# A layer step with attention, spatial gating and a squared-ReLU feed-forward

A Trainium2 kernel in Tile, and a series of changes to it. Each change is traced through the code, then its result is given.

Every large product but the first streams weight pieces into `w_raw`; the first takes them from the `w_first` tiles. `halves` splits each piece into a rounded part and a rest on the scalar and vector engines, and the tensor engine adds three products per piece in PSUM. Attention, most norms and the transposes and matmuls of the spatial gating unit are small functions that `products` calls between its pieces through `between_pieces`; `tc.issue_after` then keeps the following matmuls behind them. Large tiles rotate through six slots of tag `"B"`: the `w_first` tiles, `kvx`, `kzv`, `qT`, `ao`, `gv`, `AH`, `AL`, `vnat`, `SH`, `SL` and then the `FH` and `FL` tiles. Dependencies between engines come from the tracked tile accesses, while `tc.issue_after` only adds placement on one engine.

## The inputs

The reference program's inputs, by name, type and shape:

~~~text
x_prompt: float32 [1, 256, 2048]
x_sample: float32 [1, 64, 2048]
cache_attn_k: float32 [1, 1, 128, 2, 64]
cache_attn_v: float32 [1, 1, 128, 2, 64]
rel_bias_table: float32 [32, 16]
ln_mix_g: float32 [1, 2048]
w_in: float32 [1, 2048, 3328]
q_norm_g: float32 [1, 64]
k_norm_g: float32 [1, 64]
attn_sinks: float32 [1, 2, 8]
sgu_norm_g: float32 [1, 1024]
sgu_w: float32 [1, 8, 128, 128]
sgu_b: float32 [1, 8, 128]
out_norm_attn_g: float32 [1, 1024]
out_norm_sgu_g: float32 [1, 1024]
w_out: float32 [1, 2048, 2048]
ln_ffn_g: float32 [1, 2048]
w_ffn_up: float32 [1, 2048, 8192]
w_ffn_down: float32 [1, 8192, 2048]
~~~

## The kernel

This version passes the check below.

~~~python
from contextlib import ExitStack, nullcontext
import concourse.bass as bass
import concourse.tile as tile
from concourse import mybir
from concourse._compat import with_exitstack
from concourse.masks import make_identity
F32 = mybir.dt.float32
F32R = mybir.dt.float32r
I32 = mybir.dt.int32
AF = mybir.ActivationFunctionType
ALU = mybir.AluOpType
AX = mybir.AxisListType
P = 128
T = 320
TP = 384
TT = [(0, 128), (128, 128), (256, 64)]
DM = 2048
KT = DM // P
DFF = 8192
FB = 16
EPS = 1e-6
GELU_A = 0.044715
GELU_S = 0.7978845608028654
HD = 64
@with_exitstack
def hymba_step_kernel(ctx: ExitStack, tc: tile.TileContext, i, o):
    nc = tc.nc
    const = ctx.enter_context(tc.tile_pool(name="const", bufs=1))
    actp = ctx.enter_context(tc.tile_pool(name="actp", bufs=2))
    wp = ctx.enter_context(tc.tile_pool(name="wp", bufs=3))
    sm = ctx.enter_context(tc.tile_pool(name="sm", bufs=2))
    phase1 = ExitStack()
    at = phase1.enter_context(tc.tile_pool(name="at", bufs=2))
    dram = ctx.enter_context(tc.tile_pool(name="dram", bufs=1, space=bass.MemoryType.DRAM))
    ps_acc = ctx.enter_context(tc.tile_pool(name="ps_acc", bufs=2, space=bass.MemoryType.PSUM))
    ps_sc = ctx.enter_context(tc.tile_pool(name="ps_sc", bufs=1, space=bass.MemoryType.PSUM))
    ps_m = ctx.enter_context(tc.tile_pool(name="ps_m", bufs=2, space=bass.MemoryType.PSUM))
    def misc():
        return ps_m.tile([P, 512], F32, name="misc", tag="misc")
    def big(name):
        return actp.tile([P, KT, T], F32R, name=name, tag="A", bufs=2)
    def blk(name, shape, dt=F32):
        return actp.tile(shape, dt, name=name, tag="B", bufs=6)
    xv = i["xT"].rearrange("(kt p) t -> p kt t", p=P)
    xT = const.tile([P, KT, T], F32, name="xT")
    cols = const.tile([P, 58], F32, name="cols")
    g_mix, g_ffn = cols[:, 0:16], cols[:, 16:32]
    g_oa, g_os = cols[:, 32:40], cols[:, 40:48]
    g_q, g_k = cols[:, 48:49], cols[:, 49:50]
    g_sv = cols[:, 50:58]
    tab = const.tile([32, 16], F32, name="tab")
    oneh = sm.tile([32, 255], F32, name="oneh", tag="w1", bufs=3)
    nc.scalar.dma_start(out=cols, in_=i["cols"])
    nc.gpsimd.dma_start(out=oneh, in_=i["onehot"])
    nc.gpsimd.dma_start(out=tab, in_=i["table"])
    ident = const.tile([P, P], F32, name="ident")
    make_identity(nc, ident)
    nhalf = const.tile([P, 16], F32, name="nhalf")
    nc.vector.memset(nhalf, -0.5)
    warm = const.tile([P, 1], F32, name="warm")
    nc.scalar.activation(out=warm, in_=nhalf[:, 0:1], func=AF.Exp)
    idle = sm.tile([P, T], F32, name="idle", tag="w1", bufs=3)
    nc.vector.memset(idle, 0.0)
    warm_ps = misc()
    for _ in range(3):
        nc.tensor.matmul(out=warm_ps[:, 0:256], lhsT=idle[:, 0:128], rhs=idle[:, 0:256], start=True, stop=True)
    inv_1k = const.tile([P, 1], F32, name="inv_1k")
    nc.vector.memset(inv_1k, 1.0 / 1024)
    mean_dm = const.tile([P, P], F32R, name="mean_dm")
    nc.gpsimd.memset(mean_dm.bitcast(F32), 1.0 / DM)
    mean_1k = const.tile([P, P], F32R, name="mean_1k")
    nc.gpsimd.memset(mean_1k.bitcast(F32), 1.0 / 1024)
    mean_hd = const.tile([P, P], F32R, name="mean_hd")
    nc.gpsimd.memset(mean_hd.bitcast(F32), 0.0)
    for h in range(2):
        nc.gpsimd.memset(mean_hd[h * HD:(h + 1) * HD, h * HD:(h + 1) * HD].bitcast(F32), 1.0 / HD)
    hone = const.tile([P, 2], F32, name="hone")
    nc.vector.memset(hone, 0.0)
    nc.vector.memset(hone[0:HD, 0:1], 1.0)
    nc.vector.memset(hone[HD:P, 1:2], 1.0)
    loads, between, steps, narrow, carry = [], [], [], [], []
    def load(out, in_):
        for o_, i_ in [(out, in_)] + [between.pop(0) for _ in range(min(4, len(between)))]:
            with tc.issue_after(loads[-1].ins) if loads else nullcontext():
                loads.append(nc.sync.dma_start(out=o_, in_=i_))
    def halves(raw, hi, lo, pinned=False):
        pin = tc.keep_in_program_order if pinned else lambda ins: ins
        return (pin(nc.scalar.activation(out=hi, in_=raw, func=AF.Copy)).ins,
                pin(nc.vector.tensor_tensor(out=lo, in0=raw, in1=hi.bitcast(F32), op=ALU.subtract)).ins)
    def w_tiles():
        return (wp.tile([P, 4, 256], F32R, name="w_hi", tag="w_hi", bufs=3),
                wp.tile([P, 4, 256], F32R, name="w_lo", tag="w_lo", bufs=3))
    def products(w, k0, nk, c0, ps, rh, rl, deep=None, between_pieces={}):
        wv = w.rearrange("(kt p) n -> p kt n", p=P)
        behind = carry.pop() if carry else None
        steps.clear()
        for a in range(0, nk, 4):
            raw = (deep or wp).tile([P, 4, 256], F32, name="w_raw", tag="w_raw")
            hi, lo = w_tiles()
            load(raw, wv[:, k0 + a:k0 + a + 4, c0:c0 + 256])
            high, low = halves(raw, hi, lo)
            tail = isinstance(ps, list) and a + 4 == nk
            for k, g in [(k, g) for g in range(2) for k in range(4)] if tail else [(k, g) for k in range(4) for g in range(2)]:
                kk = a + k
                for x, (w_, r_) in enumerate(((hi, rh), (hi, rl), (lo, rh))):
                    out = ps[g][:, 0:T] if isinstance(ps, list) else ps[:, g, 0:T]
                    with tc.issue_after(behind) if behind else nullcontext():
                        mm = nc.tensor.matmul(out=out, lhsT=w_[:, k, g * P:(g + 1) * P], rhs=r_(kk),
                                              start=(kk == 0 and x == 0), stop=(kk == nk - 1 and x == 2))
            steps.append((high, low, mm.ins))
            if a // 4 in between_pieces:
                with tc.issue_after(mm.ins):
                    between_pieces[a // 4]()
                    behind = narrow[-1]
                if a + 4 == nk:
                    carry.append(behind)
    def sums(name):
        return sm.tile([P, T], F32, name=name, tag="ssq", bufs=2)
    def acc_tile():
        return ps_acc.tile([P, 2, 512], F32, name="acc", tag="acc")
    def product(w, k0, nk, c0, rh, rl, deep=None, apart=False, **kw):
        ps = [misc(), misc()] if apart else acc_tile()
        products(w, k0, nk, c0, ps, rh, rl, deep=deep, **kw)
        return ps
    def rstd_rows(sq, weight, eps):
        st = misc()
        for t in range(3):
            mm = nc.tensor.matmul(out=st[:, t:t + 1], lhsT=sq[:, t * P:(t + 1) * P], rhs=weight, start=True, stop=True)
        narrow.append(mm.ins)
        r = sm.tile([P, 3], F32, name="r_rows", tag="r_rows")
        nc.vector.tensor_scalar(out=r, in0=st[:, 0:3], scalar1=eps, scalar2=None, op0=ALU.add)
        rs = sm.tile([P, 3], F32, name="rs_rows", tag="rs_rows")
        nc.gpsimd.tensor_tensor(out=rs, in0=r, in1=nhalf[:, 0:3], op=ALU.pow)
        return rs
    def rstd(acc, mean, eps, out):
        hl = sm.tile([P, 2, T], F32R, name="n_hl", tag="w2", bufs=4)
        hi, lo = hl[:, 0], hl[:, 1]
        nc.scalar.activation(out=hi, in_=acc, func=AF.Copy)
        nc.vector.tensor_tensor(out=lo, in0=acc, in1=hi.bitcast(F32), op=ALU.subtract)
        ps = misc()
        nc.tensor.matmul(out=ps[:, 0:T], lhsT=mean, rhs=hi, start=True, stop=False)
        narrow.append(nc.tensor.matmul(out=ps[:, 0:T], lhsT=mean, rhs=lo, start=False, stop=True).ins)
        xt = sm.tile([P, 2, T], F32, name="n_xt", tag="w2", bufs=4)
        x, t = xt[:, 0], xt[:, 1]
        nc.vector.tensor_scalar(out=x, in0=ps[:, 0:T], scalar1=eps, scalar2=3e38, op0=ALU.add, op1=ALU.min)
        nc.vector.tensor_scalar(out=out.bitcast(I32), in0=x.bitcast(I32), scalar1=-0.5, scalar2=float(0x5F3759DF),
                                op0=ALU.mult, op1=ALU.add)
        for _ in range(3):
            nc.vector.tensor_tensor(out=t, in0=out, in1=out, op=ALU.mult)
            nc.vector.scalar_tensor_tensor(out=t, in0=t, scalar=-0.5, in1=x, op0=ALU.mult, op1=ALU.mult)
            nc.vector.scalar_tensor_tensor(out=out, in0=t, scalar=1.5, in1=out, op0=ALU.add, op1=ALU.mult)
        return out
    def spread(rs, out):
        bc = misc()
        for t, (t0, n) in enumerate(TT):
            mm = nc.tensor.matmul(out=bc[:, t0:t0 + n], lhsT=rs[:, t:t + 1].to_broadcast([P, P]),
                                  rhs=ident[:, 0:n], start=True, stop=True)
        narrow.append(mm.ins)
        nc.vector.tensor_copy(out=out, in_=bc[:, 0:T])
        return out
    def rstd_b(name):
        return sm.tile([P, T], F32, name=name, tag="rstd_b", bufs=2)
    def split(src, g, hi, lo, pinned=False):
        pin = tc.keep_in_program_order if pinned else lambda ins: ins
        pin(nc.scalar.activation(out=hi, in_=src, func=AF.Copy, scale=g))
        pin(nc.vector.scalar_tensor_tensor(out=lo, in0=src, scalar=g, in1=hi.bitcast(F32), op0=ALU.mult,
                                           op1=ALU.subtract))
    XH, XL = big("XH"), big("XL")
    xh, xl = (lambda k: XH[:, k]), (lambda k: XL[:, k])
    w_in = i["w_in"]
    qT = blk("qT", [P, 5, 8, 64])
    ao = blk("ao", [P, 8, T])
    kv_ps = acc_tile()
    q0_ps = ps_sc.tile([P, 2, 512], F32, name="q0_ps", tag="s_ps")
    wv = w_in.rearrange("(kt p) n -> p kt n", p=P)
    for a, n in [(a, 1) for a in range(8)] + [(a, 2) for a in range(8, KT, 2)]:
        if a % 4 == 0:
            ahead = blk("w_first", [P, 2, 4, 256])
        raw = ahead[:, :, a % 4:a % 4 + n]
        load(xT[:, a:a + n], xv[:, a:a + n])
        for k in range(n if a else 0):
            load(raw[:, :, k], wv[:, a + k, 0:2048].rearrange("p (j c) -> p j c", j=2)[:, :, 0:256])
        for k in range(a, a + n):
            split(xT[:, k], g_mix[:, k:k + 1], XH[:, k], XL[:, k], pinned=True)
        hi, lo = [t.rearrange("p (j k) c -> p j k c", j=2)[:, :, 0:n] for t in w_tiles()]
        if a:
            high, low = halves(raw, hi, lo, pinned=True)
        else:
            for j in range(2):
                load(raw[:, j, 0], wv[:, 0, j * 1024:j * 1024 + 256])
                high, low = halves(raw[:, j, 0], hi[:, j, 0], lo[:, j, 0], pinned=True)
        for x, (w_, r_) in enumerate(((hi, xh), (hi, xl), (lo, xh))):
            for j, k, g in [(j, k, g) for j in range(2) for k in range(n) for g in range(2)]:
                ps = q0_ps if j == 0 else kv_ps
                mm = nc.tensor.matmul(out=ps[:, g, 0:T], lhsT=w_[:, j, k, g * P:(g + 1) * P], rhs=r_(a + k),
                                      start=(a + k == 0 and x == 0), stop=(a + k == KT - 1 and x == 2))
        steps.append((high, low, mm.ins))
        if a == 5:
            b_ps = misc()
            with tc.issue_after(mm.ins):
                nc.tensor.matmul(out=b_ps[0:16, 0:255], lhsT=tab, rhs=oneh, start=True, stop=True)
        if a == 7:
            b_row = sm.tile([16, 255], F32, name="b_row", tag="w1", bufs=3)
            with tc.issue_after(low):
                nc.vector.tensor_copy(out=b_row, in_=b_ps[0:16, 0:255])
            b_dram = dram.tile([16, 15, 255], F32, name="b_dram")
            nc.gpsimd.dma_start(out=b_dram, in_=b_row[:, None, :].to_broadcast([16, 15, 255]))
    kvx = blk("kvx", [P, 768])
    kn = kvx[:, 0:448]
    vT = kvx[:, 448:768]
    nc.sync.dma_start(out=kn[:, 256:384], in_=i["ckT"])
    kzv = blk("kzv", [P, 1664])
    kz = kzv[:, 0:896].rearrange("p (h k) -> p h k", h=2)
    vz = kzv[:, 896:1664].rearrange("p (x h d) -> p x h d", x=6, h=2)
    cv = i["cv"].rearrange("k (h d) -> k h d", h=2)
    vC = vz[:, 5]
    nc.gpsimd.dma_start(out=vC[0:96], in_=cv[0:96])
    sinks = at.tile([P, 8], F32, name="sinks", bufs=1)
    nc.sync.dma_start(out=sinks, in_=i["sinks"])
    sgb = at.tile([P, 8, P], F32, name="sgb", bufs=1)
    wsT = at.tile([P, 8, P], F32, name="wsT", bufs=1)
    bias = at.tile([P, 2, 4, 192], F32, name="bias", bufs=1)
    HS = 15 * 255
    for hh in range(2):
        for p in range(2):
            for j in range(4):
                src = bass.AP(tensor=b_dram.tensor, offset=b_dram.offset + (4 * j + 2 * hh + p) * HS + 63,
                              ap=[[247, 8], [254, 8], [1, 192]])
                between.append((bias[hh * HD:(hh + 1) * HD, p, j], src))
    between.append((sgb.rearrange("p g i -> p (g i)"), i["sgu_b"].to_broadcast([P, 1024])))
    between.append((wsT, i["sgu_wT"]))
    ssq2 = sm.tile([P, 2, T], F32, name="ssq2", tag="w2", bufs=4)
    for k in range(0, KT, 2):
        sq = sm.tile([P, 2, T], F32, name="sq2", tag="w2", bufs=4) if k else ssq2
        with tc.issue_after(steps[min(8 + k // 2, 11)][0]):
            nc.scalar.activation(out=sq, in_=xT[:, k:k + 2], func=AF.Square)
        if k:
            nc.vector.tensor_tensor(out=ssq2, in0=ssq2, in1=sq, op=ALU.add)
    ssq = sums("ssq")
    nc.vector.tensor_tensor(out=ssq, in0=ssq2[:, 0], in1=ssq2[:, 1], op=ALU.add)
    rk, rx = rstd_b("rk"), rstd_b("rx")
    rq = at.tile([P, 4, 10], F32, name="rq", bufs=1)
    def evict_q(g, q_ps):
        qg = qT[:, :, 2 * g:2 * g + 2]
        nc.vector.tensor_tensor(out=qg.rearrange("p b a t -> p a b t"),
                                in0=q_ps[:, :, 0:T].rearrange("p a (b t) -> p a b t", b=5),
                                in1=rx.rearrange("p (b t) -> p b t", b=5)[:, None].to_broadcast([P, 2, 5, 64]),
                                op=ALU.mult)
        sq = sm.tile([P, 5, 2, 64], F32, name="qsq", tag="w2", bufs=4)
        nc.scalar.activation(out=sq, in_=qg, func=AF.Square)
        return sq
    def norm_q(g, sq):
        st = misc()
        for b in range(5):
            mm = nc.tensor.matmul(out=st[:, 2 * b:2 * b + 2], lhsT=sq[:, b].rearrange("p a t -> p (a t)"), rhs=hone,
                                  start=True, stop=True)
        narrow.append(mm.ins)
        r = at.tile([P, 10], F32, name="r_q", tag="r_q")
        nc.vector.tensor_scalar(out=r, in0=st[:, 0:10], scalar1=HD * EPS, scalar2=None, op0=ALU.add)
        nc.gpsimd.tensor_tensor(out=rq[:, g], in0=r, in1=nhalf[:, 0:10], op=ALU.pow)
    vn = {}
    def values():
        for x, (t0, n) in enumerate(((0, 128), (96, 96), (64, 96), (160, 96), (224, 96))):
            vps = misc()
            narrow.append(nc.tensor.transpose(out=vps[0:n, 0:P], in_=vT[:, t0:t0 + n], identity=ident).ins)
            vn[t0] = vz[:, x]
            nc.vector.tensor_copy(out=vn[t0][0:n], in_=vps[0:n, 0:P].rearrange("k (h d) -> k h d", h=2))
    q1_ps = product(w_in, 0, KT, 256, xh, xl, between_pieces={0: lambda: rstd(ssq, mean_dm, EPS, rx)})
    zk = sm.tile([P, T], F32, name="zk", tag="w2", bufs=4)
    nc.vector.tensor_tensor(out=zk, in0=kv_ps[:, 0, 0:T], in1=rx, op=ALU.mult)
    nc.vector.tensor_tensor(out=vT, in0=kv_ps[:, 1, 0:T], in1=rx, op=ALU.mult)
    ksq = sums("ksq")
    nc.scalar.activation(out=ksq, in_=zk, func=AF.Square)
    q0_sq = evict_q(0, q0_ps)
    q1_sq = []
    def first_norms():
        rstd(ksq, mean_hd, EPS, rk)
        norm_q(0, q0_sq)
        q1_sq.append(evict_q(1, q1_ps))
    def keys():
        for dst, c in ((kn[:, 0:256], slice(0, 256)), (kn[:, 384:448], slice(256, 320))):
            nc.vector.scalar_tensor_tensor(out=dst, in0=zk[:, c], scalar=g_k, in1=rk[:, c], op0=ALU.mult, op1=ALU.mult)
        for h in range(2):
            hs = slice(h * HD, (h + 1) * HD)
            nc.vector.tensor_scalar(out=kz[hs, h], in0=kn[hs], scalar1=g_q[hs], scalar2=None, op0=ALU.mult)
        nc.gpsimd.dma_start(out=kz[HD:P, 0], in_=kz[0:HD, 0])
        nc.gpsimd.dma_start(out=kz[0:HD, 1], in_=kz[HD:P, 1])
        nc.gpsimd.dma_start(out=o["kpT"], in_=kn[:, 128:256])
        nc.gpsimd.dma_start(out=o["ksT"], in_=kn[:, 384:448])
        nc.gpsimd.dma_start(out=o["vpT"], in_=vT[:, 128:256])
        nc.gpsimd.dma_start(out=o["vsT"], in_=vT[:, 256:320])
        values()
    q2_ps = product(w_in, 0, KT, 512, xh, xl,
                    between_pieces={0: first_norms, 1: lambda: norm_q(1, q1_sq[0]), 2: keys})
    nc.gpsimd.dma_start(out=vn[224][0:32], in_=cv[96:P])
    q2_sq = evict_q(2, q2_ps)
    blocks = [
        (0, 0, 64, 128, [(vn[0], 128)]),
        (64, 0, 128, 64, [(vn[0], 128)]),
        (128, 0, 192, 0, [(vn[0], 96), (vn[96], 96)]),
        (192, 64, 192, 0, [(vn[64], 96), (vn[160], 96)]),
        (256, 256, 192, 0, [(vC, 96), (vn[224], 96)]),
    ]
    sinks_pj = sinks.rearrange("x (p j) -> x p j", p=2)
    units = [(b, kv) for kv in range(2) for b in range(5)]
    probs, turned = {}, {}
    def scores(u):
        blk_, kv = units[u]
        q0, k0, nk, b0, parts = blocks[blk_]
        js = slice(2 * kv, 2 * kv + 2)
        s_ps = ps_sc.tile([P, 2, 512], F32, name="s_ps", tag="s_ps")
        for j in range(2):
            a = 2 * (2 * kv + j)
            for p in range(2):
                hs = slice(p * HD, (p + 1) * HD)
                mm = nc.tensor.matmul(out=s_ps[:, p, j * nk:(j + 1) * nk],
                                      lhsT=qT[hs, blk_, a:a + 2].rearrange("p a t -> p (a t)"),
                                      rhs=kz[hs, kv, k0:k0 + nk], start=True, stop=True)
        narrow.append(mm.ins)
        s = at.tile([P, 2, 2, 192], F32, name="s", tag="s", bufs=2)
        if nk < P:
            nc.gpsimd.memset(s[:, :, :, nk:P], 0.0)
        for p in range(2):
            for j in range(2):
                c = 2 * blk_ + p
                nc.vector.scalar_tensor_tensor(out=s[:, p, j, 0:nk], in0=s_ps[:, p, j * nk:(j + 1) * nk],
                                               scalar=rq[:, 2 * kv + j, c:c + 1],
                                               in1=bias[:, p, 2 * kv + j, b0:b0 + nk], op0=ALU.mult, op1=ALU.add)
        m = at.tile([P, 2, 2], F32, name="m", tag="m")
        nc.vector.tensor_reduce(out=m, in_=s[:, :, :, 0:nk], axis=AX.X, op=ALU.max)
        sk = sinks_pj[:, :, js]
        nc.vector.tensor_tensor(out=m, in0=m, in1=sk, op=ALU.max)
        nm = at.tile([P, 2, 2], F32, name="nm", tag="nm")
        nc.vector.tensor_scalar(out=nm, in0=m, scalar1=-1.0, scalar2=None, op0=ALU.mult)
        es = at.tile([P, 2, 2], F32, name="es", tag="es")
        nc.vector.tensor_tensor(out=es, in0=sk, in1=m, op=ALU.subtract)
        nc.scalar.activation(out=es, in_=es, func=AF.Exp)
        den = at.tile([P, 2, 2], F32, name="den", tag="den")
        for p in range(2):
            for j in range(2):
                nc.scalar.activation(out=s[:, p, j, 0:nk], in_=s[:, p, j, 0:nk], func=AF.Exp, bias=nm[:, p, j:j + 1],
                                     accum_out=den[:, p, j:j + 1])
        nc.vector.tensor_tensor(out=den, in0=den, in1=es, op=ALU.add)
        nc.vector.reciprocal(out=den, in_=den)
        nc.gpsimd.tensor_tensor(out=s[:, :, :, 0:nk], in0=s[:, :, :, 0:nk],
                                in1=den[:, :, :, None].to_broadcast([P, 2, 2, nk]), op=ALU.mult)
        probs[u] = s
    def turn(u):
        s, parts = probs.pop(u), blocks[units[u][0]][4]
        turned[u] = []
        for x, (v, n) in enumerate(parts):
            c = sum(n_ for _, n_ in parts[:x])
            pt = at.tile([P, 512], F32, name=f"pt{x}", tag=f"pt{x}", bufs=1)
            pt_ps = misc()
            for p in range(2):
                for j in range(2):
                    mm = nc.tensor.transpose(out=pt_ps[0:n, (2 * p + j) * P:(2 * p + j + 1) * P],
                                             in_=s[:, p, j, c:c + n], identity=ident)
            nc.vector.tensor_copy(out=pt[0:n], in_=pt_ps[0:n])
            turned[u].append((pt, v, n))
        narrow.append(mm.ins)
    def values_of(u):
        blk_, kv = units[u]
        q0, parts = blocks[blk_][0], turned.pop(u)
        o_ps = misc()
        for x, (pt, v, n) in enumerate(parts):
            for p in range(2):
                mm = nc.tensor.matmul(out=o_ps[p * HD:(p + 1) * HD, 0:256], lhsT=v[0:n, kv],
                                      rhs=pt[0:n, p * 256:(p + 1) * 256], start=(x == 0), stop=(x == len(parts) - 1))
        narrow.append(mm.ins)
        nc.scalar.activation(out=ao[:, 4 * kv:4 * kv + 4, q0:q0 + 64],
                             in_=o_ps[:, 0:256].rearrange("p (a q) -> p a q", a=4), func=AF.Copy)
    def attend(i):
        first = True
        for stage, u in ((values_of, i - 2), (scores, i), (turn, i - 1)):
            if 0 <= u < 10:
                with nullcontext() if first else tc.issue_after(narrow[-1]):
                    stage(u)
                first = False
    q3_ps = product(w_in, 0, KT, 768, xh, xl,
                    between_pieces={0: lambda: norm_q(2, q2_sq), 1: lambda: attend(0), 3: lambda: attend(1)})
    q3_sq = evict_q(3, q3_ps)
    def add_square(acc, src, first):
        if first:
            nc.scalar.activation(out=acc[:, 0:T], in_=src, func=AF.Square)
        else:
            sq = sm.tile([P, T], F32, name="sq", tag="w1", bufs=3)
            nc.scalar.activation(out=sq, in_=src, func=AF.Square)
            nc.gpsimd.tensor_tensor(out=acc[:, 0:T], in0=acc[:, 0:T], in1=sq, op=ALU.add)
    def gelu2(ps, out):
        z = sm.tile([P, 2, T], F32, name="z", tag="w2", bufs=4)
        nc.vector.tensor_tensor(out=z, in0=ps[:, :, 0:T], in1=rx[:, None, :].to_broadcast([P, 2, T]), op=ALU.mult)
        c = sm.tile([P, 2, T], F32, name="gc", tag="w2", bufs=4)
        nc.scalar.activation(out=c, in_=z, func=AF.Square)
        nc.vector.tensor_scalar(out=c, in0=c, scalar1=GELU_A, scalar2=1.0, op0=ALU.mult, op1=ALU.add)
        nc.gpsimd.tensor_tensor(out=c, in0=c, in1=z, op=ALU.mult)
        nc.scalar.activation(out=c, in_=c, func=AF.Tanh, scale=GELU_S)
        nc.vector.scalar_tensor_tensor(out=out, in0=c, scalar=1.0, in1=z, op0=ALU.add, op1=ALU.mult)
    gv = blk("gv", [P, 8, T])
    def sums_rows(name):
        t = at.tile([P, TP], F32, name=name, tag="ssq_rows", bufs=1)
        nc.gpsimd.memset(t[:, T:TP], 0.0)
        return t
    acc_v = sums_rows("acc_v")
    for g in range(4):
        v_ps = product(w_in, 0, KT, 2304 + g * 256, xh, xl, between_pieces={
            **({0: lambda: norm_q(3, q3_sq)} if g == 0 else {}),
            1: lambda: attend(2 * g + 2), 3: lambda: attend(2 * g + 3)})
        gelu2(v_ps, gv[:, 2 * g:2 * g + 2])
        for a in range(2 * g, 2 * g + 2):
            add_square(acc_v, gv[:, a], a == 0)
            nc.gpsimd.tensor_scalar(out=gv[:, a], in0=gv[:, a], scalar1=g_sv[:, a:a + 1], scalar2=None, op0=ALU.mult)
    nc.gpsimd.memset(wsT[HD:P, :, 0:HD], 0.0)
    vnat = blk("vnat", [P, 2, 1024])
    vnat_s = at.tile([P, 1024], F32, name="vnat_s", bufs=1)
    nc.gpsimd.memset(vnat_s[HD:P], 0.0)
    rv = []
    def by_rows(*ths):
        for t, h in ths:
            (t0, n), vps = TT[t], misc()
            for a in range(4):
                mm = nc.tensor.transpose(out=vps[0:n, a * P:(a + 1) * P], in_=gv[:, 4 * h + a, t0:t0 + n],
                                         identity=ident)
            dst = vnat[:, t] if t < 2 else vnat_s[0:HD]
            nc.scalar.activation(out=dst[:, h * 512:(h + 1) * 512], in_=vps[0:n], func=AF.Copy,
                                 scale=rv[0][0:n, t:t + 1])
        narrow.append(mm.ins)
        if ths[-1] == (2, 1):
            nc.gpsimd.dma_start(out=o["sgu_v"], in_=vnat_s[0:HD])
    def spatial(*gs):
        for g in gs:
            sp_ps = misc()
            cs = slice(g * P, (g + 1) * P)
            for b in range(2):
                nc.tensor.matmul(out=sp_ps[:, b * P:(b + 1) * P], lhsT=vnat[:, b, cs], rhs=wsT[:, g], start=True,
                                 stop=True)
            mm = nc.tensor.matmul(out=sp_ps[:, 256:T], lhsT=vnat_s[:, cs], rhs=wsT[:, g, 0:HD], start=True, stop=True)
            nc.vector.tensor_tensor(out=gv[:, g, 0:256].rearrange("p (b i) -> p b i", b=2),
                                    in0=sp_ps[:, 0:256].rearrange("p (b i) -> p b i", b=2),
                                    in1=sgb[:, g, None, :].to_broadcast([P, 2, P]), op=ALU.add)
            nc.vector.tensor_tensor(out=gv[:, g, 256:T], in0=sp_ps[:, 256:T], in1=sgb[:, g, 0:HD], op=ALU.add)
        narrow.append(mm.ins)
    def last_values():
        attend(11)
        with tc.issue_after(narrow[-1]):
            rv.append(rstd_rows(acc_v, inv_1k, 4 * EPS))
    acc_s = sums("acc_s")
    rs_a, rm_a = [], rstd_b("rm_a")
    u_pieces = {
        0: {1: lambda: attend(10), 3: last_values},
        1: {0: lambda: by_rows((0, 0), (1, 0)), 1: lambda: by_rows((2, 0), (0, 1)),
            2: lambda: by_rows((1, 1), (2, 1)), 3: lambda: spatial(0, 1)},
        2: {0: lambda: spatial(2, 3), 1: lambda: spatial(4, 5), 2: lambda: spatial(6, 7)},
        3: {0: lambda: rs_a.append(rstd_rows(acc_a, inv_1k, EPS)), 2: lambda: spread(rs_a[0], rm_a)}}
    gus = {}
    def gate(g):
        sp = gv[:, 2 * g:2 * g + 2]
        nc.vector.scalar_tensor_tensor(out=sp, in0=sp, scalar=0.5, in1=gus[g], op0=ALU.mult, op1=ALU.mult)
        for a in range(2 * g, 2 * g + 2):
            add_square(acc_s, gv[:, a], a == 0)
            nc.scalar.activation(out=SH[:, a], in_=gv[:, a], func=AF.Copy, scale=g_os[:, a:a + 1])
    for g in range(4):
        u_ps = product(w_in, 0, KT, 1280 + g * 256, xh, xl, between_pieces=u_pieces.get(g, {}))
        if g == 0:
            acc_a = sums_rows("acc_a")
            AH, AL = blk("AH", [P, 8, T], F32R), blk("AL", [P, 8, T], F32R)
            SH = blk("SH", [P, 8, T], F32R)
        for x in range(2):
            a, (high, low, _) = 2 * g + x, steps[2 * x + 1]
            with tc.issue_after(high), tc.issue_after(low):
                split(ao[:, a], g_oa[:, a:a + 1], AH[:, a], AL[:, a])
        for x, a in enumerate(range(3 * g, min(3 * g + 3, 8))):
            with tc.issue_after(steps[x][0]):
                add_square(acc_a, ao[:, a], a == 0)
        if g:
            gate(g - 1)
        gus[g] = sm.tile([P, 2, T], F32, name="gu", tag="w2", bufs=4)
        gelu2(u_ps, gus[g])
    gate(3)
    phase1.close()
    wf = ctx.enter_context(tc.tile_pool(name="wf", bufs=7))
    SL = blk("SL", [P, 8, T], F32R)
    H2H, H2L = big("H2H"), big("H2L")
    acc_x = sums("acc_x")
    rm_s = rstd_b("rm_s")
    for half, (hi, lo, rm) in enumerate(((AH, AL, rm_a), (SH, SL, rm_s))):
        for g in range(8):
            ps = product(i["w_out"], 8 * half, 8, g * 256, lambda k: hi[:, k], lambda k: lo[:, k], wf)
            t = sm.tile([P, 2, T], F32, name="to", tag="w2", bufs=4)
            nc.vector.tensor_tensor(out=t, in0=ps[:, :, 0:T], in1=rm[:, None, :].to_broadcast([P, 2, T]), op=ALU.mult)
            x1 = xT[:, 2 * g:2 * g + 2]
            nc.vector.tensor_tensor(out=x1, in0=x1, in1=t, op=ALU.add)
            if half == 0:
                with tc.issue_after(steps[0][1]):
                    nc.vector.scalar_tensor_tensor(out=SL[:, g], in0=gv[:, g], scalar=g_os[:, g:g + 1],
                                                   in1=SH[:, g].bitcast(F32), op0=ALU.mult, op1=ALU.subtract)
            if half == 0 and g == 2:
                rstd(acc_s, mean_1k, EPS, rm_s)
            if half == 1:
                for k in range(2 * g, 2 * g + 2):
                    split(xT[:, k], g_ffn[:, k:k + 1], H2H[:, k], H2L[:, k])
                    add_square(acc_x, xT[:, k], k == 0)
    r2 = rstd(acc_x, mean_dm, EPS, rstd_b("r2"))
    hh_, hl_ = (lambda k: H2H[:, k]), (lambda k: H2L[:, k])
    yv = o["yT"].rearrange("(kt p) t -> p kt t", p=P)
    nb = DFF // (FB * P)
    for b in range(nb):
        FH = [blk(f"FH{h}", [P, 8, T], F32R) for h in range(2)]
        FL = [blk(f"FL{h}", [P, 8, T], F32R) for h in range(2)]
        for g in range(FB // 2):
            ps = product(i["w_up"], 0, KT, (b * FB + 2 * g) * P, hh_, hl_, wf)
            t = sm.tile([P, 2, T], F32, name="tf", tag="w2", bufs=4)
            nc.vector.scalar_tensor_tensor(out=t, in0=ps[:, :, 0:T], scalar=0.0, in1=r2[:, None, :].to_broadcast([P, 2, T]),
                                           op0=ALU.max, op1=ALU.mult)
            nc.scalar.activation(out=t, in_=t, func=AF.Square)
            fs = slice(2 * (g % 4), 2 * (g % 4) + 2)
            fh, fl = FH[g // 4][:, fs], FL[g // 4][:, fs]
            nc.scalar.activation(out=fh, in_=t, func=AF.Copy)
            nc.vector.tensor_tensor(out=fl, in0=t, in1=fh.bitcast(F32), op=ALU.subtract)
        fh_, fl_ = (lambda k: FH[k // 8][:, k % 8]), (lambda k: FL[k // 8][:, k % 8])
        for g in range(8):
            last, end = b == nb - 1, b == nb - 1 and g == 7
            ps = product(i["w_down"], b * FB, FB, g * 256, fh_, fl_, wf, apart=end)
            parts = [(2 * g, 1, ps[0][:, None, 0:T]), (2 * g + 1, 1, ps[1][:, None, 0:T])] if end else \
                [(2 * g, 2, ps[:, :, 0:T])]
            for a, n, p in parts:
                nc.vector.tensor_tensor(out=xT[:, a:a + n], in0=xT[:, a:a + n], in1=p, op=ALU.add)
                if last:
                    nc.sync.dma_start(out=yv[:, a:a + n], in_=xT[:, a:a + n])
def _onehot():
    import numpy as np
    lo = [0, 1, 2, 3, 4, 5, 6, 7, 8, 12, 16, 23, 32, 46, 64, 91]
    e = np.zeros((32, 255), np.float32)
    for m in range(255):
        n = 191 - m
        b = max(x for x in range(16) if lo[x] <= abs(n))
        e[b + (16 if n < 0 else 0), m] = 1.0
    return e
_OUTS = {"yT": [2048, 320], "kpT": [128, 128], "ksT": [128, 64], "vpT": [128, 128], "vsT": [128, 64],
         "sgu_v": [64, 1024]}
def kernel(**inputs):
    import numpy as np
    import concourse.bacc as _bacc
    from concourse.bass_utils import run_bass_kernel_spmd as _run
    f = {k: np.asarray(v) for k, v in inputs.items()}
    c = np.ascontiguousarray
    def col(g, n):
        return g.reshape(n, 128).T
    sink = f["attn_sinks"][0].reshape(4, 2, 2)
    feeds = {
        "xT": c(np.concatenate([f["x_prompt"][0], f["x_sample"][0]], 0).T),
        "cols": c(np.concatenate([
            col(f["ln_mix_g"][0], 16), col(f["ln_ffn_g"][0], 16),
            col(f["out_norm_attn_g"][0], 8), col(f["out_norm_sgu_g"][0], 8),
            np.tile(f["q_norm_g"][0], 2)[:, None], np.tile(f["k_norm_g"][0], 2)[:, None],
            col(f["sgu_norm_g"][0], 8)], 1)),
        "ckT": c(f["cache_attn_k"][0, 0].reshape(128, 128).T),
        "cv": c(f["cache_attn_v"][0, 0].reshape(128, 128)),
        "sinks": c(np.repeat(sink.transpose(1, 2, 0).reshape(2, 8), 64, 0)),
        "onehot": _onehot(),
        "table": c(f["rel_bias_table"]),
        "sgu_b": c(f["sgu_b"][0].reshape(1, 1024)),
        "sgu_wT": c(f["sgu_w"][0].transpose(2, 0, 1)),
        "w_in": c(f["w_in"][0]),
        "w_out": c(f["w_out"][0]),
        "w_up": c(f["w_ffn_up"][0]),
        "w_down": c(f["w_ffn_down"][0]),
    }
    nc = _bacc.Bacc("TRN2", target_bir_lowering=False, num_devices=1)
    i = {k: nc.dram_tensor("in_" + k, v.shape, mybir.dt.from_np(v.dtype), kind="ExternalInput").ap()
         for k, v in feeds.items()}
    o = {k: nc.dram_tensor("out_" + k, s, F32, kind="ExternalOutput").ap() for k, s in _OUTS.items()}
    with tile.TileContext(nc, schedule_with_timeline_sim=True) as tc:
        hymba_step_kernel(tc, i, o)
    r = _run(nc, [{"in_" + k: v for k, v in feeds.items()}], core_ids=[0]).results[0]
    g = {k: np.asarray(r["out_" + k]) for k in _OUTS}
    y = c(g["yT"].T)
    def heads(a):
        return c(a.T).reshape(1, 1, a.shape[1], 2, 64)
    return (y[0:256].reshape(1, 256, 2048), y[256:320].reshape(1, 64, 2048),
            heads(g["kpT"]), heads(g["vpT"]), heads(g["ksT"]), heads(g["vsT"]),
            g["sgu_v"].reshape(1, 1, 64, 1024))
~~~

## The check

Each version is built for the chip and then run in the instruction-level simulator with its race detector on. The run must end, and the outputs must be finite and agree with the reference within bounds. A version can fail by a data race (a PSUM bank conflict among them), a semaphore race, a deadlock, NaN or inf, wrong values, a read of memory that it has not written, or a refusal by the build. The simulator fills memory that was never written with NaN and refuses most reads of bytes that still belong to an earlier tile. Tile gives a tile its slot at its first write; tiles of one tag take their slots in the order in which the code first writes them, while other ready work may be reordered; a deadlock over slots is found when the kernel is built.

## Change 1, to the kernel above

~~~diff
--- before.py
+++ after.py
@@ -491,9 +491,8 @@
             x1 = xT[:, 2 * g:2 * g + 2]
             nc.vector.tensor_tensor(out=x1, in0=x1, in1=t, op=ALU.add)
             if half == 0:
-                with tc.issue_after(steps[0][1]):
-                    nc.vector.scalar_tensor_tensor(out=SL[:, g], in0=gv[:, g], scalar=g_os[:, g:g + 1],
-                                                   in1=SH[:, g].bitcast(F32), op0=ALU.mult, op1=ALU.subtract)
+                nc.vector.scalar_tensor_tensor(out=SL[:, g], in0=gv[:, g], scalar=g_os[:, g:g + 1],
+                                               in1=SH[:, g].bitcast(F32), op0=ALU.mult, op1=ALU.subtract)
             if half == 0 and g == 2:
                 rstd(acc_s, mean_1k, EPS, rm_s)
             if half == 1:
~~~

The change drops the `tc.issue_after(steps[0][1])` block around the vector instruction that writes `SL[:, g]` in the first half of the `w_out` loop. Two things are to be checked: whether each `SL[:, g]` write is still ordered after the writes of `gv` and `SH` and before the second half's matmuls read it, and whether `SL`'s first write still finds a tag `"B"` slot.

`SL[:, g]` reads `gv[:, g]` and `SH[:, g]`. In `gate` a vector instruction writes `gv`, and the scalar `activation` with `scale=g_os[:, a:a + 1]` writes `SH`; all four calls stand before `phase1.close()`. The Trainium skill's page "VectorE: DVE Perf Modes" says that a same-engine read directly after a write can see stale data when no semaphore stands between; that wait comes from the tracked accesses, not from `tc.issue_after`. `steps[0][1]` is the `low` of the product's first weight piece; it writes a `w_lo` tile and none of these operands. The eight iterations write slices 0 to 7, and the second half's matmuls read them as `rl`, again tracked pairs. Both orders hold.

When `SL` is first written, `AH`, `AL`, `SH` and `gv` hold four of the six slots. `vnat` is last read by `spatial(6, 7)` and `ao` by `split` at `g == 3`. Neither reader needs `SL`, and every earlier tile of the tag has had its first write, so `SL` gets a slot.

Verdict: it passes the check.

Result: the version passed the check.

## Change 2, to the kernel above

This one passes the check and is taken as given; some later changes start from it.

~~~diff
--- before.py
+++ after.py
@@ -464,7 +464,7 @@
         if g == 0:
             acc_a = sums_rows("acc_a")
             AH, AL = blk("AH", [P, 8, T], F32R), blk("AL", [P, 8, T], F32R)
-            SH = blk("SH", [P, 8, T], F32R)
+            SH, SL = blk("SH", [P, 8, T], F32R), blk("SL", [P, 8, T], F32R)
         for x in range(2):
             a, (high, low, _) = 2 * g + x, steps[2 * x + 1]
             with tc.issue_after(high), tc.issue_after(low):
~~~

## Change 3, on top of change 2

~~~diff
--- before.py
+++ after.py
@@ -411,54 +411,32 @@
             add_square(acc_v, gv[:, a], a == 0)
             nc.gpsimd.tensor_scalar(out=gv[:, a], in0=gv[:, a], scalar1=g_sv[:, a:a + 1], scalar2=None, op0=ALU.mult)
     nc.gpsimd.memset(wsT[HD:P, :, 0:HD], 0.0)
+    rv = rstd_rows(acc_v, inv_1k, 4 * EPS)
     vnat = blk("vnat", [P, 2, 1024])
     vnat_s = at.tile([P, 1024], F32, name="vnat_s", bufs=1)
     nc.gpsimd.memset(vnat_s[HD:P], 0.0)
-    rv = []
-    def by_rows(*ths):
-        for t, h in ths:
-            (t0, n), vps = TT[t], misc()
+    for t, (t0, n) in enumerate(TT):
+        for h in range(2):
+            vps = misc()
             for a in range(4):
-                mm = nc.tensor.transpose(out=vps[0:n, a * P:(a + 1) * P], in_=gv[:, 4 * h + a, t0:t0 + n],
-                                         identity=ident)
+                nc.tensor.transpose(out=vps[0:n, a * P:(a + 1) * P], in_=gv[:, 4 * h + a, t0:t0 + n], identity=ident)
             dst = vnat[:, t] if t < 2 else vnat_s[0:HD]
-            nc.scalar.activation(out=dst[:, h * 512:(h + 1) * 512], in_=vps[0:n], func=AF.Copy,
-                                 scale=rv[0][0:n, t:t + 1])
-        narrow.append(mm.ins)
-        if ths[-1] == (2, 1):
-            nc.gpsimd.dma_start(out=o["sgu_v"], in_=vnat_s[0:HD])
-    def spatial(*gs):
-        for g in gs:
-            sp_ps = misc()
-            cs = slice(g * P, (g + 1) * P)
-            for b in range(2):
-                nc.tensor.matmul(out=sp_ps[:, b * P:(b + 1) * P], lhsT=vnat[:, b, cs], rhs=wsT[:, g], start=True,
-                                 stop=True)
-            mm = nc.tensor.matmul(out=sp_ps[:, 256:T], lhsT=vnat_s[:, cs], rhs=wsT[:, g, 0:HD], start=True, stop=True)
-            nc.vector.tensor_tensor(out=gv[:, g, 0:256].rearrange("p (b i) -> p b i", b=2),
-                                    in0=sp_ps[:, 0:256].rearrange("p (b i) -> p b i", b=2),
-                                    in1=sgb[:, g, None, :].to_broadcast([P, 2, P]), op=ALU.add)
-            nc.vector.tensor_tensor(out=gv[:, g, 256:T], in0=sp_ps[:, 256:T], in1=sgb[:, g, 0:HD], op=ALU.add)
-        narrow.append(mm.ins)
-    def last_values():
-        attend(11)
-        with tc.issue_after(narrow[-1]):
-            rv.append(rstd_rows(acc_v, inv_1k, 4 * EPS))
+            nc.scalar.activation(out=dst[:, h * 512:(h + 1) * 512], in_=vps[0:n], func=AF.Copy, scale=rv[0:n, t:t + 1])
+    nc.gpsimd.dma_start(out=o["sgu_v"], in_=vnat_s[0:HD])
+    for g in range(8):
+        sp_ps = misc()
+        cs = slice(g * P, (g + 1) * P)
+        for b in range(2):
+            nc.tensor.matmul(out=sp_ps[:, b * P:(b + 1) * P], lhsT=vnat[:, b, cs], rhs=wsT[:, g], start=True, stop=True)
+        nc.tensor.matmul(out=sp_ps[:, 256:T], lhsT=vnat_s[:, cs], rhs=wsT[:, g, 0:HD], start=True, stop=True)
+        nc.vector.tensor_tensor(out=gv[:, g, 0:256].rearrange("p (b i) -> p b i", b=2),
+                                in0=sp_ps[:, 0:256].rearrange("p (b i) -> p b i", b=2),
+                                in1=sgb[:, g, None, :].to_broadcast([P, 2, P]), op=ALU.add)
+        nc.vector.tensor_tensor(out=gv[:, g, 256:T], in0=sp_ps[:, 256:T], in1=sgb[:, g, 0:HD], op=ALU.add)
     acc_s = sums("acc_s")
     rs_a, rm_a = [], rstd_b("rm_a")
-    u_pieces = {
-        0: {1: lambda: attend(10), 3: last_values},
-        1: {0: lambda: by_rows((0, 0), (1, 0)), 1: lambda: by_rows((2, 0), (0, 1)),
-            2: lambda: by_rows((1, 1), (2, 1)), 3: lambda: spatial(0, 1)},
-        2: {0: lambda: spatial(2, 3), 1: lambda: spatial(4, 5), 2: lambda: spatial(6, 7)},
-        3: {0: lambda: rs_a.append(rstd_rows(acc_a, inv_1k, EPS)), 2: lambda: spread(rs_a[0], rm_a)}}
-    gus = {}
-    def gate(g):
-        sp = gv[:, 2 * g:2 * g + 2]
-        nc.vector.scalar_tensor_tensor(out=sp, in0=sp, scalar=0.5, in1=gus[g], op0=ALU.mult, op1=ALU.mult)
-        for a in range(2 * g, 2 * g + 2):
-            add_square(acc_s, gv[:, a], a == 0)
-            nc.scalar.activation(out=SH[:, a], in_=gv[:, a], func=AF.Copy, scale=g_os[:, a:a + 1])
+    u_pieces = {0: {1: lambda: attend(10), 3: lambda: attend(11)}, 3: {0: lambda: rs_a.append(rstd_rows(acc_a, inv_1k, EPS)), 2: lambda: spread(rs_a[0], rm_a)}}
+    SH = SL = None
     for g in range(4):
         u_ps = product(w_in, 0, KT, 1280 + g * 256, xh, xl, between_pieces=u_pieces.get(g, {}))
         if g == 0:
@@ -472,14 +450,15 @@
         for x, a in enumerate(range(3 * g, min(3 * g + 3, 8))):
             with tc.issue_after(steps[x][0]):
                 add_square(acc_a, ao[:, a], a == 0)
-        if g:
-            gate(g - 1)
-        gus[g] = sm.tile([P, 2, T], F32, name="gu", tag="w2", bufs=4)
-        gelu2(u_ps, gus[g])
-    gate(3)
+        gu = sm.tile([P, 2, T], F32, name="gu", tag="w2", bufs=4)
+        gelu2(u_ps, gu)
+        sp = gv[:, 2 * g:2 * g + 2]
+        nc.vector.scalar_tensor_tensor(out=sp, in0=sp, scalar=0.5, in1=gu, op0=ALU.mult, op1=ALU.mult)
+        for a in range(2 * g, 2 * g + 2):
+            add_square(acc_s, gv[:, a], a == 0)
+            split(gv[:, a], g_os[:, a:a + 1], SH[:, a], SL[:, a])
     phase1.close()
     wf = ctx.enter_context(tc.tile_pool(name="wf", bufs=7))
-    SL = blk("SL", [P, 8, T], F32R)
     H2H, H2L = big("H2H"), big("H2L")
     acc_x = sums("acc_x")
     rm_s = rstd_b("rm_s")
@@ -490,10 +469,6 @@
             nc.vector.tensor_tensor(out=t, in0=ps[:, :, 0:T], in1=rm[:, None, :].to_broadcast([P, 2, T]), op=ALU.mult)
             x1 = xT[:, 2 * g:2 * g + 2]
             nc.vector.tensor_tensor(out=x1, in0=x1, in1=t, op=ALU.add)
-            if half == 0:
-                with tc.issue_after(steps[0][1]):
-                    nc.vector.scalar_tensor_tensor(out=SL[:, g], in0=gv[:, g], scalar=g_os[:, g:g + 1],
-                                                   in1=SH[:, g].bitcast(F32), op0=ALU.mult, op1=ALU.subtract)
             if half == 0 and g == 2:
                 rstd(acc_s, mean_1k, EPS, rm_s)
             if half == 1:
~~~

The change runs the row norm, transposes and spatial matmuls before the `u` loop, gates each group in its own iteration, and writes `SL` there through `split`. Two things are to be checked: whether `gv[:, 2 * g:2 * g + 2]` holds the spatial result before `gu` multiplies it, and whether `vnat`, `AH`, `AL`, `SH` and `SL` can take tag `"B"` slots in first-write order.

The transposes for 3 values of `t` and 2 of `h` now read `gv` in code that stands before the `u` loop, and their activations take `rv[0:n, t:t + 1]` from the tile that `rstd_rows` returns. The eight spatial iterations follow and write `gv[:, g, 0:256]` and `gv[:, g, 256:T]`, all 320 columns of every slice. The multiplication by `gu` is traced later, inside the `u` loop, on the same slices. The tracked write order puts the spatial result under each `gu`.

`vnat` is first written while only `qT`, `kvx`, `kzv`, `ao` and `gv` can hold slots, so it is the sixth. `AH`, `AL`, `SH` and `SL` come next, at `g == 0`, and need four. `kvx` ended in `keys`, `qT` in `scores(9)`, `vnat` in the last spatial matmuls, and `kzv` ends in `values_of(9)`, which `attend(11)` traces in piece 3 of that same product, before `AH` is written. None of those readers needs the new tiles. With `ao` and `gv`, the total is six of six.

Verdict: it passes the check.

Result: the version passed the check.

## Change 4, on top of change 2

~~~diff
--- before.py
+++ after.py
@@ -452,13 +452,7 @@
             2: lambda: by_rows((1, 1), (2, 1)), 3: lambda: spatial(0, 1)},
         2: {0: lambda: spatial(2, 3), 1: lambda: spatial(4, 5), 2: lambda: spatial(6, 7)},
         3: {0: lambda: rs_a.append(rstd_rows(acc_a, inv_1k, EPS)), 2: lambda: spread(rs_a[0], rm_a)}}
-    gus = {}
-    def gate(g):
-        sp = gv[:, 2 * g:2 * g + 2]
-        nc.vector.scalar_tensor_tensor(out=sp, in0=sp, scalar=0.5, in1=gus[g], op0=ALU.mult, op1=ALU.mult)
-        for a in range(2 * g, 2 * g + 2):
-            add_square(acc_s, gv[:, a], a == 0)
-            nc.scalar.activation(out=SH[:, a], in_=gv[:, a], func=AF.Copy, scale=g_os[:, a:a + 1])
+    SH = SL = None
     for g in range(4):
         u_ps = product(w_in, 0, KT, 1280 + g * 256, xh, xl, between_pieces=u_pieces.get(g, {}))
         if g == 0:
@@ -472,14 +466,15 @@
         for x, a in enumerate(range(3 * g, min(3 * g + 3, 8))):
             with tc.issue_after(steps[x][0]):
                 add_square(acc_a, ao[:, a], a == 0)
-        if g:
-            gate(g - 1)
-        gus[g] = sm.tile([P, 2, T], F32, name="gu", tag="w2", bufs=4)
-        gelu2(u_ps, gus[g])
-    gate(3)
+        gu = sm.tile([P, 2, T], F32, name="gu", tag="w2", bufs=4)
+        gelu2(u_ps, gu)
+        sp = gv[:, 2 * g:2 * g + 2]
+        nc.vector.scalar_tensor_tensor(out=sp, in0=sp, scalar=0.5, in1=gu, op0=ALU.mult, op1=ALU.mult)
+        for a in range(2 * g, 2 * g + 2):
+            add_square(acc_s, gv[:, a], a == 0)
+            split(gv[:, a], g_os[:, a:a + 1], SH[:, a], SL[:, a])
     phase1.close()
     wf = ctx.enter_context(tc.tile_pool(name="wf", bufs=7))
-    SL = blk("SL", [P, 8, T], F32R)
     H2H, H2L = big("H2H"), big("H2L")
     acc_x = sums("acc_x")
     rm_s = rstd_b("rm_s")
@@ -490,10 +485,6 @@
             nc.vector.tensor_tensor(out=t, in0=ps[:, :, 0:T], in1=rm[:, None, :].to_broadcast([P, 2, T]), op=ALU.mult)
             x1 = xT[:, 2 * g:2 * g + 2]
             nc.vector.tensor_tensor(out=x1, in0=x1, in1=t, op=ALU.add)
-            if half == 0:
-                with tc.issue_after(steps[0][1]):
-                    nc.vector.scalar_tensor_tensor(out=SL[:, g], in0=gv[:, g], scalar=g_os[:, g:g + 1],
-                                                   in1=SH[:, g].bitcast(F32), op0=ALU.mult, op1=ALU.subtract)
             if half == 0 and g == 2:
                 rstd(acc_s, mean_1k, EPS, rm_s)
             if half == 1:
~~~

The change replaces the delayed `gate` calls with gating in the same iteration of the `u` loop, and writes `SL` there through `split` instead of in the `w_out` loop. Two things are to be checked: whether `SH` and `SL` find tag `"B"` slots at their first writes, and whether `by_rows` and `spatial` have finished with `gv[:, 2 * g:2 * g + 2]` before `gu` multiplies it.

First writes in tag `"B"` follow the code: `AH`, `AL`, then `SH` and `SL` through `split` at `g == 0`, and only then `vnat`, whose first writer is `by_rows((0, 0), (1, 0))` at `g == 1`. `qT`, `kvx` and `kzv` are finished by `attend(11)`, so beside `ao` and `gv` there are four slots, and `SH` and `SL` get theirs. All six are then held, and `vnat` is a seventh.

The two activations of that piece wait for `vnat` and keep both `misc` slots. `by_rows((2, 0), (0, 1))` needs a third. The matmuls of `a == 8` stand behind its transposes through `behind`, so the pieces `a == 8`, `a == 12` and `a == 0` of `g == 2` fill the three `w_hi` slots. The next `high` gets none, and `split` of `ao[:, 4]` stands behind it, so `ao` is never released. `gv`, `AH`, `AL`, `SH` and `SL` have later readers too. The circle is closed.

At the second place `gv[:, 0:2]` is multiplied before `by_rows` reads it, a value fault, but slots are settled first, at build.

Verdict: it deadlocks.

Result: the version deadlocked.

~~~text
DeadlockException: Deadlock detected!
Tile vnat_1919 (needed by I-2150, InstActivation from kernel.py::425) is waiting for a slot of tag 'B' of pool 'actp' (bufs=6); all of that tag's slots are held by AH_2081, AL_2082, SH_2083, SL_2084, ao_120, gv_1020.
Tile misc_2187 (needed by I-2188, InstMatmult from kernel.py::422) is waiting for a slot of tag 'misc' (without tag= or offset=, a tile's tag is its name) of pool 'ps_m' (bufs=2); all of that tag's slots are held by misc_2145, misc_2151.
Tile w_hi_2361 (needed by I-2364, InstActivation from kernel.py::88) is waiting for a slot of tag 'w_hi' (without tag= or offset=, a tile's tag is its name) of pool 'wp' (bufs=3); all of that tag's slots are held by w_hi_2200, w_hi_2243, w_hi_2319.
[cut]
~~~

## Change 5, on top of change 3

~~~diff
--- before.py
+++ after.py
@@ -469,6 +469,10 @@
             nc.vector.tensor_tensor(out=t, in0=ps[:, :, 0:T], in1=rm[:, None, :].to_broadcast([P, 2, T]), op=ALU.mult)
             x1 = xT[:, 2 * g:2 * g + 2]
             nc.vector.tensor_tensor(out=x1, in0=x1, in1=t, op=ALU.add)
+            if half == 0:
+                with tc.issue_after(steps[0][1]):
+                    nc.vector.scalar_tensor_tensor(out=SL[:, g], in0=gv[:, g], scalar=g_os[:, g:g + 1],
+                                                   in1=SH[:, g].bitcast(F32), op0=ALU.mult, op1=ALU.subtract)
             if half == 0 and g == 2:
                 rstd(acc_s, mean_1k, EPS, rm_s)
             if half == 1:
~~~

The change adds, in the first half of the `w_out` loop, a vector instruction that writes `SL[:, g]` again from `gv` and `SH`, behind `steps[0][1]`. Two things are to be checked: whether `gv` and `SH` still hold, at that point, the values from which `split` made `SL`, and whether the added accesses let the tag `"B"` slots be released in time for `FH` and `FL`.

In the `u` loop `split` writes `SH[:, a]` as `gv[:, a]` times `g_os[:, a:a + 1]`, and `SL[:, a]` as that product minus `hi.bitcast(F32)`. The added instruction has the same operands, the same `op0=ALU.mult` and the same `op1=ALU.subtract`. After that `split`, no line writes those slices of `gv` or `SH` again, so each of the eight rewrites stores the value already there. No reader of `SL` stands between the two writes; the second half's matmuls come after both and are tracked against the rewrite.

During the first half `gv`, `AH`, `AL`, `SH` and `SL` hold five slots; `ao` ended at `g == 3` of the `u` loop and `vnat` before that loop. The added read keeps `gv` until `g == 7` of the first half, where `AH` and `AL` end as well. `SH` and `SL` end with the second half. None of these readers waits for an `FH` or `FL` tile, and `steps[0][1]` is the `low` of the current product. The four tiles of the first block therefore find slots.

Verdict: it passes the check.

Result: the version passed the check.

## Change 6, to the kernel above

~~~diff
--- before.py
+++ after.py
@@ -472,11 +472,13 @@
         for x, a in enumerate(range(3 * g, min(3 * g + 3, 8))):
             with tc.issue_after(steps[x][0]):
                 add_square(acc_a, ao[:, a], a == 0)
-        if g:
-            gate(g - 1)
-        gus[g] = sm.tile([P, 2, T], F32, name="gu", tag="w2", bufs=4)
-        gelu2(u_ps, gus[g])
-    gate(3)
+        gu = sm.tile([P, 2, T], F32, name="gu", tag="w2", bufs=4)
+        gelu2(u_ps, gu)
+        sp = gv[:, 2 * g:2 * g + 2]
+        nc.vector.scalar_tensor_tensor(out=sp, in0=sp, scalar=0.5, in1=gu, op0=ALU.mult, op1=ALU.mult)
+        for a in range(2 * g, 2 * g + 2):
+            add_square(acc_s, gv[:, a], a == 0)
+            nc.scalar.activation(out=SH[:, a], in_=gv[:, a], func=AF.Copy, scale=g_os[:, a:a + 1])
     phase1.close()
     wf = ctx.enter_context(tc.tile_pool(name="wf", bufs=7))
     SL = blk("SL", [P, 8, T], F32R)
~~~

The change replaces the delayed `gate` calls with the same multiplication, `add_square` and `SH` write in each group's own iteration of the `u` loop. Two things are to be checked: whether `gv[:, 2 * g:2 * g + 2]` already holds the output of `spatial` when `gu` multiplies it, and whether `gu`, `z` and `gc` fit the four slots of tag `"w2"`.

`by_rows` runs in the pieces of `g == 1`, `spatial(0, 1)` in the last piece of `g == 1`, and `spatial(2, 3)` in piece 0 of `g == 2`. The multiplication by `gu` now stands at the end of each iteration, so `gv[:, 0:2]` is gated at `g == 0` and `gv[:, 2:4]` at `g == 1`, both before their spatial step. Tracked accesses keep that code order.

The transposes of slices 0 and 1 therefore read gated values, and columns 0 to 255 of `vnat` and `vnat_s` are wrong; `vnat_s[0:HD]` goes out as `sgu_v`. Afterwards `spatial` overwrites `gv[:, 0:4]`, and `gu` is lost there. `SH[:, 0:4]` keeps the early product, and `SL` subtracts it from the ungated `gv`, so their sum lacks the gate; `acc_s` squares the wrong values too. Slices 4 to 7 are gated after their spatial step.

`z`, `gc` and `gu` need three of the four `"w2"` slots, so that place holds. `yT` and `sgu_v` are wrong, while the four key and value outputs left in `keys`.

Verdict: it gives wrong values.

Result: the version gave wrong values.

~~~text
output 0 (1, 256, 2048): relative error 5.210e-01 (under 2e-2 is asked for); farthest at (0, 21, 1496): 1.4376477003097534 for -3.7110190391540527
output 1 (1, 64, 2048): relative error 5.077e-01 (under 2e-2 is asked for); farthest at (0, 27, 1068): 1.4154932498931885 for 6.318535804748535
output 2 (1, 1, 128, 2, 64): relative error 4.516e-07 (under 2e-2 is asked for); farthest at (0, 0, 7, 0, 25): -0.6547700762748718 for -0.6547726988792419
output 3 (1, 1, 128, 2, 64): relative error 4.472e-07 (under 2e-2 is asked for); farthest at (0, 0, 92, 0, 29): 1.0039998292922974 for 1.0040029287338257
output 4 (1, 1, 64, 2, 64): relative error 4.542e-07 (under 2e-2 is asked for); farthest at (0, 0, 29, 1, 8): 1.3250125646591187 for 1.325009822845459
[cut]
~~~

## Change 7, on top of change 1

This one passes the check and is taken as given; later changes start from it.

~~~diff
--- before.py
+++ after.py
@@ -464,7 +464,7 @@
         if g == 0:
             acc_a = sums_rows("acc_a")
             AH, AL = blk("AH", [P, 8, T], F32R), blk("AL", [P, 8, T], F32R)
-            SH = blk("SH", [P, 8, T], F32R)
+            SH, SL = blk("SH", [P, 8, T], F32R), blk("SL", [P, 8, T], F32R)
         for x in range(2):
             a, (high, low, _) = 2 * g + x, steps[2 * x + 1]
             with tc.issue_after(high), tc.issue_after(low):
~~~

## Change 8, on top of change 7

~~~diff
--- before.py
+++ after.py
@@ -411,6 +411,7 @@
             add_square(acc_v, gv[:, a], a == 0)
             nc.gpsimd.tensor_scalar(out=gv[:, a], in0=gv[:, a], scalar1=g_sv[:, a:a + 1], scalar2=None, op0=ALU.mult)
     nc.gpsimd.memset(wsT[HD:P, :, 0:HD], 0.0)
+    rv = rstd_rows(acc_v, inv_1k, 4 * EPS)
     vnat = blk("vnat", [P, 2, 1024])
     vnat_s = at.tile([P, 1024], F32, name="vnat_s", bufs=1)
     nc.gpsimd.memset(vnat_s[HD:P], 0.0)
@@ -472,14 +473,15 @@
         for x, a in enumerate(range(3 * g, min(3 * g + 3, 8))):
             with tc.issue_after(steps[x][0]):
                 add_square(acc_a, ao[:, a], a == 0)
-        if g:
-            gate(g - 1)
-        gus[g] = sm.tile([P, 2, T], F32, name="gu", tag="w2", bufs=4)
-        gelu2(u_ps, gus[g])
-    gate(3)
+        gu = sm.tile([P, 2, T], F32, name="gu", tag="w2", bufs=4)
+        gelu2(u_ps, gu)
+        sp = gv[:, 2 * g:2 * g + 2]
+        nc.vector.scalar_tensor_tensor(out=sp, in0=sp, scalar=0.5, in1=gu, op0=ALU.mult, op1=ALU.mult)
+        for a in range(2 * g, 2 * g + 2):
+            add_square(acc_s, gv[:, a], a == 0)
+            split(gv[:, a], g_os[:, a:a + 1], SH[:, a], SL[:, a])
     phase1.close()
     wf = ctx.enter_context(tc.tile_pool(name="wf", bufs=7))
-    SL = blk("SL", [P, 8, T], F32R)
     H2H, H2L = big("H2H"), big("H2L")
     acc_x = sums("acc_x")
     rm_s = rstd_b("rm_s")
@@ -490,9 +492,6 @@
             nc.vector.tensor_tensor(out=t, in0=ps[:, :, 0:T], in1=rm[:, None, :].to_broadcast([P, 2, T]), op=ALU.mult)
             x1 = xT[:, 2 * g:2 * g + 2]
             nc.vector.tensor_tensor(out=x1, in0=x1, in1=t, op=ALU.add)
-            if half == 0:
-                nc.vector.scalar_tensor_tensor(out=SL[:, g], in0=gv[:, g], scalar=g_os[:, g:g + 1],
-                                               in1=SH[:, g].bitcast(F32), op0=ALU.mult, op1=ALU.subtract)
             if half == 0 and g == 2:
                 rstd(acc_s, mean_1k, EPS, rm_s)
             if half == 1:
~~~

The change adds an early `rstd_rows` call on `acc_v`, gates each group in its own `u` iteration, and writes `SL` there through `split`. Two things are to be checked: whether `by_rows` and `spatial` have done their reads and writes of `gv[:, 2 * g:2 * g + 2]` before `gu` multiplies it, and whether `by_rows` finds the row scales in `rv[0]` after both assignments of `rv`.

At `g == 0` the loop multiplies `gv[:, 0:2]` by `gu`, while `by_rows` reads it only in the pieces of `g == 1`. That order would spoil values, but slots are settled earlier, at build. The early `rv` is replaced by `rv = []`; `last_values` appends the row scales in piece 3 of `g == 0`, so `rv[0]` is valid in `by_rows`.

What decides is tag `"B"`. `split` now writes `SH` and `SL` at `g == 0`, after `AH` and `AL`, and with `ao` and `gv` all six slots are held. `vnat`, first written in `by_rows((0, 0), (1, 0))`, is a seventh. Its two waiting activations keep both `misc` slots, and the transposes of `by_rows((2, 0), (0, 1))` get none. Through `behind` the matmuls from `a == 8` on wait for those transposes, so three unread weight pieces hold the three `w_hi` slots. The `high` of `a == 4` at `g == 2` cannot be written, `split` of `ao[:, 4]` stands behind it, and `ao` keeps its slot. The other five tiles have later uses, so `vnat` waits without end.

Verdict: it deadlocks.

Result: the version deadlocked.

~~~text
DeadlockException: Deadlock detected!
Tile vnat_1927 (needed by I-2158, InstActivation from kernel.py::426) is waiting for a slot of tag 'B' of pool 'actp' (bufs=6); all of that tag's slots are held by AH_2089, AL_2090, SH_2091, SL_2092, ao_120, gv_1020.
Tile misc_2195 (needed by I-2196, InstMatmult from kernel.py::423) is waiting for a slot of tag 'misc' (without tag= or offset=, a tile's tag is its name) of pool 'ps_m' (bufs=2); all of that tag's slots are held by misc_2153, misc_2159.
Tile w_hi_2369 (needed by I-2372, InstActivation from kernel.py::88) is waiting for a slot of tag 'w_hi' (without tag= or offset=, a tile's tag is its name) of pool 'wp' (bufs=3); all of that tag's slots are held by w_hi_2208, w_hi_2251, w_hi_2327.
[cut]
~~~
